# A change to a kernel

A Trainium2 kernel in raw Bass. Each change is traced through the code before it is run; then its result is given, and at the end why.

## The inputs

From the reference program:

~~~python
D_MODEL = 1024
BATCH = 1
SEQ = 128
DEPTH = 2
DEC_BATCH = 1
DEC_SEQ = 256
PAST_LEN = 128
GRID_W = 64
N_HEADS = 4
DK = D_MODEL // 8
DV = D_MODEL // 4
DK_TOT = N_HEADS * DK
DV_TOT = N_HEADS * DV
GATE_RANK = 16
GATE_TAU = 16.0
CHUNK = 64
N_GLA = (DEPTH + 1) // 2
N_MLSTM = DEPTH // 2
GLA_IN = 2 * DK_TOT + 2 * DV_TOT + 2 * GATE_RANK
MLSTM_IN = 2 * DK_TOT + 2 * DV_TOT + 4 * N_HEADS
N_GROUPS = 4
EXPERTS_PER_GROUP = 8
N_EXPERTS = N_GROUPS * EXPERTS_PER_GROUP
D_EXPERT = D_MODEL // 4
TOP_K_IN_GROUP = 2
DN_ALPHA = (2.0 * DEPTH) ** 0.25
DN_BETA = (8.0 * DEPTH) ** -0.25
LN_EPS = 1e-5
kernel_name = "hybrid_gla_mlstm_hmoe_diffusion_step"
F32 = jnp.float32
~~~

The reference program's inputs, by name, type and shape:

~~~text
x_prompt: float32 [1, 128, 1024]
x_sample: float32 [1, 256, 1024]
state_gla_S: float32 [1, 1, 2, 4, 128, 256]
state_mlstm_C: float32 [1, 1, 2, 4, 128, 256]
state_mlstm_n: float32 [1, 1, 2, 4, 128]
state_mlstm_m: float32 [1, 1, 2, 4]
c: float32 [1, 1024]
c_ctx: float32 [1024]
gla_w_in: float32 [1, 1024, 3104]
gla_w_gate: float32 [1, 2, 16, 512]
gla_b_gate: float32 [1, 2, 512]
gla_norm_g: float32 [1, 1024]
gla_w_out: float32 [1, 1024, 1024]
mlstm_w_in: float32 [1, 1024, 3088]
mlstm_b_gates: float32 [1, 4, 4]
mlstm_norm_g: float32 [1, 1024]
mlstm_w_out: float32 [1, 1024, 1024]
adaln_w: float32 [2, 1024, 6144]
adaln_b: float32 [2, 6144]
ln_g: float32 [2, 2, 1024]
ln_b: float32 [2, 2, 1024]
moe_w_group: float32 [2, 1024, 4]
moe_b_group: float32 [2, 4]
moe_w_expert: float32 [2, 1024, 32]
moe_b_expert: float32 [2, 32]
moe_w_gate: float32 [2, 32, 1024, 256]
moe_w_up: float32 [2, 32, 1024, 256]
moe_w_down: float32 [2, 32, 256, 1024]
~~~

## The kernel

This version passes the check below. Parts that the changes do not touch are left out, as marked.

~~~python
from contextlib import ExitStack
import numpy as np
import concourse.bass as bass
from concourse import mybir
F32 = mybir.dt.float32
BF16 = mybir.dt.bfloat16
I32 = mybir.dt.int32
ALU = mybir.AluOpType
ACT = mybir.ActivationFunctionType
AX = mybir.AxisListType.X
P = 128
D = 1024
KD = D // P
DEPTH = 2
N_CTX, N_LAT = 128, 256
N = N_CTX + N_LAT
NT = N // P
GRID_W = 64
H = 4
DK, DV = 128, 256
MV = DV // P
RANK = 16
TAU = 16.0
CH = 64
NCH = N // CH
NGRP, EPG = 4, 8
NE = NGRP * EPG
DE = 256
FE = DE // P
EPS = 1e-5
ALPHA = (2.0 * DEPTH) ** 0.25
CAP = 64
NS = 2 * N
NSP = NS + CAP
MAXJ = N // CAP - 1
MAXL = (NS - 1) // CAP // 2 * 2 + 2
SC = NS // P
G = 2
PIECE = 2048
CT = 4
MODN = PIECE // CT
MROUNDS = 6 * D // PIECE
BIG = 3.0e38
STREAMS = ((0, 0, N_CTX), (1, N_CTX, N))
G_MOD, G_HEAD, G_OUT, G_EXP = MROUNDS * KD // 3, H, 2, NE
ORDER = []
# ... lines 47 to 53 left out
GROUP = {what: n for n, what in enumerate(ORDER)}
EXP_AT = [GROUP["exp", l, 0] for l in range(DEPTH)]
N_GROUPS = [EXP_AT[l] + NE for l in range(DEPTH)]
MOD_BANK = {(0, 0): 2, (0, 1): 3, (0, 2): 4, (1, 0): 2, (1, 1): 3, (1, 2): 6}
AFTER = ((0, 3), (1, 0), (1, 3))
OUT_W = (256, 128, 128)
OUT_CHUNKS = [(j, c) for j in range(3) for c in range(OUT_W[j] // P)]
OUT_BANK = {2: 6, 3: 7, 4: 2}
N_STATES = 10
CHAIN = {(1, 0): (2, 3, 4, 5), (1, 1): (5, 4, 3, 2), (0, 0): (0, 1), (0, 1): (1, 0)}
def chain_steps(dirs):
    out = []
    for s in range(4):
        for lat, d in CHAIN:
            if d in dirs and s < len(CHAIN[lat, d]):
                out.append((lat, d, s, CHAIN[lat, d][s], (not lat) or s < 3))
    return out
def state_places(l):
    past, out = {}, []
    for dirs in (((0, 1),) if l == 0 else ((0,), (1,))):
        for lat, d, s, n, more in chain_steps(dirs):
            if more:
                out.append((6 + n % 2, past.get(n % 2)))
                past[n % 2] = len(out) - 1
    return out
def is_neg(v):
    return isinstance(v, int) and v < 0
def backbone_step(nc, A, O):
    ctx = ExitStack()
    with ctx:
        def sb(name, shape, dt=F32):
            return ctx.enter_context(nc.sbuf_tensor(name, shape, dt))
        def sem(name):
            return ctx.enter_context(nc.semaphore(name))
        bank = [ctx.enter_context(nc.psum_tensor(f"bank{i}", [P, 512], F32)) for i in range(8)]
        ring = sb("ring", [P, G, 3, PIECE])
# ... lines 90 to 110 left out
        ident = sb("ident", [P, P])
# ... lines 112 to 126 left out
        REGION = 22656
        region = sb("region", [P, REGION])
        taken = {"mix": 0, "moe": 0}
        def part(stage, *dims):
            size = int(np.prod(dims))
            a = taken[stage]
            taken[stage] += size
            assert taken[stage] <= REGION, (stage, taken)
            v = region[:, a:a + size]
            if len(dims) == 2:
                v = v.rearrange("p (a b) -> p a b", a=dims[0])
            if len(dims) == 3:
                v = v.rearrange("p (a b c) -> p a b c", a=dims[0], b=dims[1])
            if len(dims) == 4:
                v = v.rearrange("p (a b c d) -> p a b c d", a=dims[0], b=dims[1], c=dims[2])
            return v
# ... lines 143 to 180 left out
        mfin = sb("mfin", [H, 2])
        xg = part("moe", KD, NSP)
        yg = part("moe", KD, NSP)
        htok = part("moe", NT, D)
        cw = part("moe", SC, N)
        ysl = region[:, 0:SC * D].rearrange("p (a b) -> p a b", a=SC)
        sel = region[:, KD * NSP:KD * NSP + NT * NS].rearrange("p (a b) -> p a b", a=NT)
        pw = zT[:, 0:6, :].rearrange("p a b -> p (a b)").rearrange("p (a b) -> p a b", a=NT)
        htw = hT[:, 0:2, :].rearrange("p a b -> p (a b)")
        sg = part("moe", DE)
        hid = part("moe", DE)
        hidT = part("moe", FE, G * CAP)
        xs = part("moe", KD, G * CAP)
        lgt = part("moe", NT, NGRP + NE)
        R = {n: sb("r_" + n, [P, NT]) for n in ("gmax", "gpm", "gsum", "gw", "m1", "m2", "pm", "dd", "den", "w1", "w2", "s1", "s2")}
        gsc = sb("gsc", [P, NT, NGRP])
        goh = sb("goh", [P, NT, NGRP])
        e4 = part("moe", NT, NGRP, EPG)
        es = part("moe", NT, EPG)
        esc = part("moe", NT, EPG)
        eoh = part("moe", 2, NT, EPG)
        o12 = part("moe", 2, NT, NE)
        mb = sb("mb", [P, NT, NE], BF16)
        cnt = sb("cnt", [P, NE])
        cums = sb("cums", [P, NE])
        offs = sb("offs", [P, NE])
        slt = part("moe", NT, NE)
        offi = sb("offi", [1, NE], I32)
        xrow = [hT[0:1, 2 + i, 0:MAXJ * NE].rearrange("p (a b) -> p a b", a=MAXJ) for i in range(4)]
        xone = hT[0:1, 6, 0:MAXJ * NE]
        xlist = sb("xlist", [1, 2 * MAXL + 1])
        xlisti = sb("xlisti", [1, 2 * MAXL + 1], I32)
        evens = sb("evens", [1, MAXL // 2])
        S = {n: sem(n) for n in (
            "small_in", "c_in", "x_in", "state_in", "consts", "sc_zero", "silu_c", "mod_sb", "mod_cols", "z_norm", "y_ready", "mod_ready", "h_ready",
            "pj_ready", "pj_free", "gates_in", "logit_sb", "gate_sp", "gate_d", "e_ready",
            "scaled", "kt_ready", "kt_sb", "sc_ready", "am_ready", "num_ready", "num_sb", "ds_ready",
            "state_ready", "mean_ready", "cent", "sq_ready", "var_ready", "std_ready", "o_ready", "den_free", "num_cp",
            "fin_state", "yscaled", "z_ready", "lmean", "lcent", "lsq", "lvar", "lstd",
            "rt_ready", "rt_done", "gexp_in", "gexp", "assign", "ranks", "slots", "lists", "pw_ready", "xg_ready",
            "cw_ready", "xs_ready", "gu_ready", "sg_ready", "hid_ready", "ht_ready", "ht_sb", "dn_ready", "ya_done", "yd_done", "ysl_ready",
            "rows_ready", "rows_sb", "exp_in", "exp_out", "colps", "colsb", "y_out", "m_out", "fin_m",
            "dve_step", "act_step", "pool_step", "heads_done", "wgt_in", "wgate_in", "ring_back")}
        out_state = [sem(f"out_state{b}") for b in range(2)]
        used = [sem(f"used{j}") for j in range(3)]
        landed = [[sem(f"landed{u}_{j}") for j in range(3)] for u in range(G)]
        X = [{n: sem(f"x{n}{l}") for n in ("land", "xs", "gu", "sg", "hid", "ht", "hts", "dn", "ya", "yd")} for l in range(DEPTH)]
        SMALL = [(modb[:, :, :], A["modb"]), (lng[:, :, :], A["lng"]), (lnb[:, :, :], A["lnb"]),
                 (hng[:, :, :], A["hng"]), (posr[:, :, :], A["posr"]), (posc[:, :, :], A["posc"]),
                 (wglr[:, :, :], A["wglr"]), (bgate[:, :], A["bgate"]), (wrt[:, :, :, :], A["wrt"]), (brt[:, :, :], A["brt"]),
                 (n0[:, :], A["n0"]), (m0[:, :], A["m0"]), (bgt[:, :], A["bgt"])]
        N_SMALL = 16 * len(SMALL)
        N_CONST = 18
        PJ_HEAD = 2 + NT + MV
        N_PJ_L0 = 1 + 2 * H + H * PJ_HEAD + KD + 2 * NT + 2 * KD + SC + 2 * SC + KD
        PJ_END = [[1 + 2 * H + PJ_HEAD * (h + 1) for h in range(H)],
# ... lines 237 to 239 left out
        def _(sp):
            sp.dma_start(cT[:, :, :], A["cT"]).then_inc(S["c_in"], 16)
            def load(g, src, widths=(PIECE,) * 3):
                for j in range(3):
                    if g >= G:
                        sp.wait_ge(used[j], g - G + 1)
                    sp.dma_start(ring[:, g % G, j, 0:widths[j]], src(j)).then_inc(landed[g % G][j], 16)
            for g, (what, l, n) in enumerate(ORDER):
                if what == "mod":
                    load(g, lambda j: A["w_mod"][(l * G_MOD + n) * 3 + j])
                    if l == 0 and n == 2:
                        sp.dma_start(xT[:, :, :], A["xT"]).then_inc(S["x_in"], 16)
                    if l == 0 and n == G_MOD - 1:
                        sp.dma_start(st0[:, :, :], A["st_gla"]).then_inc(S["state_in"], 16)
                    continue
                if what == "in":
# ... lines 256 to 265 left out
                if l == 0:
                    sp.wait_ge(S["heads_done"], 1)
                    sp.dma_start(st0[:, :, :], A["st_ml"]).then_inc(S["state_in"], 16)
                assert g0 % G == 0
                p0 = l * NE // G
                def bring(i, u, j):
                    sp.dma_start(ring[:, u, j, :], A["w_moe"][bass.ds((l * NE + G * i + u) * 3 + j, 1)].rearrange("a p n -> p (a n)"))\
                      .then_inc(landed[u][j], 16)
                def up_weights(i):
                    for u in range(G):
                        sp.wait_ge(used[0], G * i + (g0 + u - G + 1))
                        bring(i, u, 0)
                    if isinstance(i, int) and i == 0:
                        sp.wait_ge(used[1], g0)
                    else:
                        sp.wait_ge(S["gu_ready"], i + p0)
                    for u in range(G):
                        bring(i, u, 1)
                def down_weights(i):
                    for u in range(G):
                        if isinstance(i, int) and i == 0:
                            sp.wait_ge(used[2], g0 + u - G + 1)
                        else:
                            sp.wait_ge(S["dn_ready"], G * i + (l * NE + u - G + 1))
                        bring(i, u, 2)
                up_weights(0)
                down_weights(0)
                up_weights(1)
                with sp.Fori(2, NE // G) as i:
                    up_weights(i)
                    down_weights(i - 1)
                down_weights(NE // G - 1)
                sp.wait_ge(S["lists"], l + 1)
                n_ext = sp.value_load(xlisti[0:1, 2 * MAXL:2 * MAXL + 1], min_val=0, max_val=MAXL // 2)
                with sp.If(n_ext > 0):
                    sp.wait_ge(S["gu_ready"], p0 + NE // G)
                    sp.wait_ge(S["dn_ready"], (l + 1) * NE)
                    with sp.Fori(0, n_ext) as i:
                        for u in range(G):
                            e = sp.value_load(xlisti[0:1, bass.ds(i * G + u, 1)], min_val=0, max_val=NE - 1)
                            for j in range(3):
                                sp.dma_start(ring[:, u, j, :],
                                             A["w_moe"][bass.ds((e + l * NE) * 3 + j, 1)].rearrange("a p n -> p (a n)"))\
                                  .then_inc(X[l]["land"], 16)
                        sp.wait_ge(X[l]["dn"], i * G + G)
                        sp.sem_inc(S["ring_back"], 1)
            for k in range(0, KD, 2):
                sp.wait_ge(S["y_ready"], k + 2)
                sp.dma_start(O["y"][:, k:k + 2], xT[:, k:k + 2, :]).then_inc(S["y_out"], 16)
            sp.wait_ge(S["y_out"], 16 * KD // 2)
        @block.gpsimd
        def _(pool):
            steps = [0]
            def own(ins):
                steps[0] += 1
                ins.then_inc(S["pool_step"], 1)
                pool.wait_ge(S["pool_step"], steps[0])
# ... lines 323 to 386 left out
        def _(pe):
            n_pj = [0]
            def pj():
                n = n_pj[0]
                n_pj[0] += 1
                if n >= 2:
                    pe.wait_ge(S["pj_free"], n - 1)
                return bank[n % 2]
            read_pieces = []
            def mm(out, lhsT, rhs, start, stop):
                ins = pe.matmul(out, lhsT, rhs, start=start, stop=stop, skip_group_check=True)
                if read_pieces and start and not stop:
                    ins.then_inc(used[read_pieces.pop()], 1)
                return ins
            n_ds = [0]
            def piece(gg, j):
                pe.wait_ge(landed[gg % G][j], 16 * (gg // G + 1))
                return ring[:, gg % G, j, :]
            def mod_piece(l, i):
                r, k = divmod(i, KD)
                w = piece(GROUP["mod", l, i // 3], i % 3).rearrange("p (c n) -> p c n", c=CT)
                b = bank[MOD_BANK[l, r]]
                for c in range(CT):
                    ins = pe.matmul(b[c * P // CT:(c + 1) * P // CT, :], scT[:, k, :], w[:, c, :],
                                    start=k == 0, stop=k == KD - 1, skip_group_check=True)
                    if c == 0 and read_pieces:
                        ins.then_inc(used[read_pieces.pop()], 1)
                ins.then_inc(used[i % 3], 1)
            def mod_turn(l, r):
                pe.wait_ge(S["mod_sb"], l * MROUNDS + r + 1)
                b = bank[MOD_BANK[l, r]]
                for c in range(MODN // P):
                    ins = pe.transpose(b[:, c * P:(c + 1) * P], modrow[:, c * P:(c + 1) * P], ident[:, :])
                ins.then_inc(S["mod_cols"], 1)
# ... lines 421 to 442 left out
            def project(l, h, n):
                project_half(l, h, 2 * n)
                project_half(l, h, 2 * n + 1)
            def head_mean(l, h):
                n = l * H + h
                pe.wait_ge(S["num_sb"], n + 1)
                for m in range(MV):
                    ins = mm(bank[4][:, 0:N], ones_v[:, :], num[:, m, :], m == 0, m == MV - 1)
                ins.then_inc(S["mean_ready"], 1)
            def head_var(l, h):
                n = l * H + h
                pe.wait_ge(S["sq_ready"], n + 1)
                if n >= 1:
                    pe.wait_ge(S["std_ready"], n)
                for m in range(MV):
                    ins = mm(bank[4][:, 0:N], ones_v[:, :], nsq[:, m, :], m == 0, m == MV - 1)
                ins.then_inc(S["var_ready"], 1)
            def attend_gla(h):
# ... lines 461 to 498 left out
                for x, (lat, d, s, n, more) in enumerate(steps):
# ... lines 500 to 512 left out
                    if more:
# ... lines 514 to 517 left out
                        mm(bank[bk][:, 0:DV], ktok[q, d, n // 2, :], vt[q, b, n // 2, :],
                           True, True).then_inc(S["ds_ready"], 1)
                        n_ds[0] += 1
                        made[lat, d, s] = n_ds[0]
                    if x == len(steps) - 1:
                        ins.then_inc(S["num_ready"], 1)
            def attend_mlstm(h):
# ... lines 525 to 538 left out
                for d in range(2):
                    for r in (wrow, einr, mir):
                        o = pj()
                        mm(o[:, 0:N], rowsel[:, h, :], r[0:H, d, :], True, True).then_inc(S["pj_ready"], 1)
                if h >= 1:
                    head_mean(1, h - 1)
# ... lines 545 to 549 left out
                for d in range(2):
# ... lines 551 to 570 left out
                    for x, (lat, d, s, n, more) in enumerate(steps):
# ... lines 572 to 582 left out
                        if more:
# ... lines 584 to 589 left out
                            mm(bank[bk][:, 0:DV], kw, vt[q, b, n // 2, :],
                               True, True).then_inc(S["ds_ready"], 1)
                            n_ds[0] += 1
                            made[lat, d, s] = n_ds[0]
# ... lines 594 to 596 left out
            def out_products(l, c, heads):
                q, (j, at) = c // len(OUT_CHUNKS), OUT_CHUNKS[c % len(OUT_CHUNKS)]
                w = piece(GROUP["out", l, q], j)[:, 0:OUT_W[j] * KD].rearrange("p (k n) -> p k n", k=KD)
                if 0 in heads:
                    if c in OUT_BANK:
                        n_pj[0] += 1
                        out_banks[c] = bank[OUT_BANK[c]]
                    else:
                        out_banks[c] = pj()
                for k in range(MV * heads[0], MV * heads[-1] + MV):
                    ins = mm(out_banks[c][:, 0:N], w[:, k, at * P:(at + 1) * P], oT[:, k, :], k == 0, k == KD - 1)
                return ins
            def finish_heads(l):
                begun = 0
                pe.wait_ge(S["o_ready"], (l + 1) * H - 1)
                pe.wait_ge(S["state_ready"], N_STATES * H * (l + 1))
                for step in ((head_mean, 1, head_var, 2) if l == 0 else (2, head_mean, 1, head_var, 2)):
                    if isinstance(step, int):
                        for _ in range(step):
                            out_products(l, begun, list(range(H - 1)))
                            begun += 1
                    else:
                        step(l, H - 1)
                return begun
            def out_projection(l, begun):
                pe.wait_ge(S["o_ready"], (l + 1) * H)
                for c in range(KD):
                    j, at = OUT_CHUNKS[c % len(OUT_CHUNKS)]
                    out_products(l, c, [H - 1] if c < begun else list(range(H))).then_inc(S["pj_ready"], 1)
                    if c >= 1:
                        norm_mean(2 * l, c - 1)
                    if at == OUT_W[j] // P - 1:
                        read_pieces.append(j)
            def norm_mean(x, k):
                pe.wait_ge(S["z_ready"], x * KD + k + 1)
                return mm(bank[4][:, 0:N], ones_d[:, :], zT[:, k, :], k == 0, k == KD - 1)
            def layer_norm(x):
                norm_mean(x, KD - 1).then_inc(S["lmean"], 1)
                for k in range(KD):
                    pe.wait_ge(S["lsq"], x * KD + k + 1)
                    ins = mm(bank[5][:, 0:N], ones_d[:, :], hT[:, k, :], k == 0, k == KD - 1)
                ins.then_inc(S["lvar"], 1)
# ... lines 639 to 660 left out
            def gather(l):
# ... lines 662 to 669 left out
                for c in range(SC):
                    b = pj()
                    for t in range(NT):
                        ins = pe.transpose(b[:, t * P:(t + 1) * P], pw[:, t, c * P:(c + 1) * P], ident[:, :])
                    ins.then_inc(S["pj_ready"], 1)
            def up_half(j, sig=None):
                for k in range(j * KD // 2, (j + 1) * KD // 2):
                    for u in range(G):
                        at = (k - j * KD // 2) * 2 * DE
                        ins = pe.matmul(bank[2][u * CAP:(u + 1) * CAP, :], xs[:, k, u * CAP:(u + 1) * CAP],
                                        ring[:, u, j, at:at + 2 * DE], start=k == 0, stop=k == KD - 1, skip_group_check=True)
                        if sig is not None and k == (j + 1) * KD // 2 - 1:
                            ins.then_inc(sig, 1)
                return ins
            def turn_hidden(sig):
                for f in range(FE):
                    ins = pe.transpose(bank[3][:, f * P:(f + 1) * P], hid[:, f * P:(f + 1) * P], ident[:, :])
                ins.then_inc(sig, 1)
            def down(u, sig):
                w = ring[:, u, 2, :].rearrange("p (f n) -> p f n", f=FE)
                for k in range(KD):
                    for f in range(FE):
                        ins = pe.matmul(bank[4 + u][:, k * CAP:(k + 1) * CAP], w[:, f, k * P:(k + 1) * P],
                                        hidT[:, f, u * CAP:(u + 1) * CAP], start=f == 0, stop=f == FE - 1, skip_group_check=True)
                ins.then_inc(sig, 1)
            def experts(l):
                g0 = EXP_AT[l]
                p0 = l * NE // G
                assert not read_pieces
                at = lambda i: i * 16 + 16 * (g0 // G + 1)
                def up_first(i):
                    pe.wait_ge(S["xs_ready"], i + (p0 + 1))
                    if not (isinstance(i, int) and p0 + i == 0):
                        pe.wait_ge(S["hid_ready"], i + p0)
                    for u in range(G):
                        pe.wait_ge(landed[u][0], at(i))
                    up_half(0, used[0])
                def up_second(i):
                    for u in range(G):
                        pe.wait_ge(landed[u][1], at(i))
                    up_half(1).then_inc(S["gu_ready"], 1)
                def turn_step(i):
                    pe.wait_ge(S["hid_ready"], i + (p0 + 1))
                    pe.sem_inc(used[1], G)
                    turn_hidden(S["ht_ready"])
                def down_step(i):
                    pe.wait_ge(S["ht_sb"], i + (p0 + 1))
                    if not (isinstance(i, int) and p0 + i == 0):
                        pe.wait_ge(S["ya_done"], i + p0)
                        pe.wait_ge(S["yd_done"], i + p0)
                    if not (isinstance(i, int) and i == 0):
                        pe.sem_inc(used[2], G)
                    for u in range(G):
                        pe.wait_ge(landed[u][2], at(i))
                        down(u, S["dn_ready"])
                up_first(0)
                up_second(0)
                up_first(1)
                turn_step(0)
                up_second(1)
                down_step(0)
                with pe.Fori(2, NE // G) as i:
                    up_first(i)
                    turn_step(i - 1)
                    up_second(i)
                    down_step(i - 1)
                turn_step(NE // G - 1)
                down_step(NE // G - 1)
                pe.wait_ge(S["ya_done"], p0 + NE // G)
                pe.wait_ge(S["yd_done"], p0 + NE // G)
                pe.sem_inc(used[2], G)
                pe.wait_ge(S["lists"], l + 1)
                n_ext = pe.value_load(xlisti[0:1, 2 * MAXL:2 * MAXL + 1], min_val=0, max_val=MAXL // 2)
                with pe.If(n_ext > 0):
                    with pe.Fori(0, n_ext) as i:
                        pe.wait_ge(X[l]["xs"], i + 1)
                        pe.wait_ge(X[l]["land"], i * 96 + 96)
                        up_half(0)
                        up_half(1).then_inc(X[l]["gu"], 1)
                        pe.wait_ge(X[l]["hid"], i + 1)
                        turn_hidden(X[l]["ht"])
                        pe.wait_ge(X[l]["hts"], i + 1)
                        for u in range(G):
                            down(u, X[l]["dn"])
                        pe.wait_ge(X[l]["ya"], i + 1)
                        pe.wait_ge(X[l]["yd"], i + 1)
            def combine(l):
                pe.wait_ge(S["cw_ready"], l + 1)
                for c in range(SC):
                    for q in range(2):
                        b = pj()
                        for k in range(4):
                            ins = pe.transpose(b[:, k * P:(k + 1) * P], yg[:, 4 * q + k, c * P:(c + 1) * P], ident[:, :])
                        ins.then_inc(S["pj_ready"], 1)
                        if l == 0 and q == 1:
                            mod_piece(1, c)
                if l == 0:
                    for i in range(SC, KD):
                        mod_piece(1, i)
                pe.wait_ge(S["ysl_ready"], l + 1)
                for k in range(KD):
                    b = pj()
# ... lines 772 to 850 left out
        def _(act):
# ... lines 852 to 859 left out
            def own(ins):
                steps[0] += 1
                ins.then_inc(S["act_step"], 1)
                act.wait_ge(S["act_step"], steps[0])
            def pj():
                n_pj[0] += 1
                act.wait_ge(S["pj_ready"], n_pj[0])
                return bank[(n_pj[0] - 1) % 2]
            def free(ins):
                ins.then_inc(S["pj_free"], 1)
# ... lines 870 to 885 left out
            def head_square(l, h):
                act.wait_ge(S["cent"], l * H + h + 1)
                f(nsq[:, :, :], num[:, :, :], ACT.Square).then_inc(S["sq_ready"], 1)
            def head_std(l, h):
                act.wait_ge(S["var_ready"], l * H + h + 1)
                if l * H + h >= 1:
                    act.wait_ge(S["o_ready"], l * H + h)
                f(rs, bank[4][:, 0:N], ACT.Sqrt, bias=epst[:, 0:1]).then_inc(S["std_ready"], 1)
            def attend_gla(h):
                for d in range(2):
                    act.wait_ge(S["kt_ready"], 2 * h + d + 1)
                    if h >= 1:
                        act.wait_ge(S["ds_ready"], N_STATES * h)
                    f(ktok[:, d, :, :], bank[7][:, 0:N], ACT.Copy).then_inc(S["kt_sb"], 1)
                if h >= 1:
                    head_square(0, h - 1)
# ... lines 902 to 912 left out
            def take_sums(h, d):
                act.wait_ge(S["num_ready"], H + 2 * h + d + 1)
                if h >= 1:
                    act.wait_ge(S["o_ready"], H + h)
                for m in range(MV):
                    ins = f((num, nsq)[d][:, m, :], bank[2 + m][:, 0:N], ACT.Copy)
                ins.then_inc(S["num_cp"], 1)
# ... lines 920 to 968 left out
            def scaled_by_gate(l, x, p):
                act.wait_ge(S["mod_ready"], MROUNDS * l + 2 + x % 2)
                for k in range(KD):
                    b = pj()
                    if x % 2 == 0 and k in OUT_BANK:
                        b = bank[OUT_BANK[k]]
                    for s, a, z in STREAMS:
                        ins = f(zT[:, k, a:z], b[:, a:z], ACT.Copy, scale=mod[:, l, p * KD + k, s:s + 1])
                    ins.then_inc(S["pj_free"], 1)
                    act.wait_ge(S["pj_free"], n_pj[0])
                    act.sem_inc(S["yscaled"], 1)
            for l in range(DEPTH):
# ... lines 981 to 1003 left out
                else:
# ... lines 1005 to 1021 left out
                    f(cols[:, :, :], bank[7][:, 0:12 * H], ACT.Copy)
                    f(dec[:, :, :], bank[7][:, 64:64 + 2 * H * NCH], ACT.Copy).then_inc(S["colsb"], 1)
                    act.wait_ge(S["colsb"], 1)
                for h in range(H):
# ... lines 1026 to 1030 left out
                for t in range(NT):
                    for q in range(2):
                        free(f(htok[:, t, q * 512:(q + 1) * 512], pj()[:, :], ACT.Copy))
                act.wait_ge(S["gexp_in"], 2 * l + 1)
                f(gsc[:, :, :], gsc[:, :, :], ACT.Exp).then_inc(S["gexp"], 1)
# ... lines 1036 to 1038 left out
                for q in range(2):
                    for k in range(KD):
                        free(f(xg[:, k, q * N:(q + 1) * N], pj()[:, 0:N], ACT.Copy))
                act.wait_ge(S["pj_free"], n_pj[0])
                act.sem_inc(S["xg_ready"], 1)
                for c in range(SC):
                    free(f(cw[:, c, :], pj()[:, 0:N], ACT.Copy))
                act.wait_ge(S["pj_free"], n_pj[0])
                act.sem_inc(S["cw_ready"], 1)
                e0 = l * NE
                p0 = l * NE // G
                def gate(i):
                    act.wait_ge(S["gu_ready"], i + (p0 + 1))
                    f(sg, bank[2][:, 0:DE], ACT.Silu).then_inc(S["sg_ready"], 1)
                def keep_hidden(i):
                    act.wait_ge(S["ht_ready"], i + (p0 + 1))
                    f(hidT.rearrange("p a b -> p (a b)"), bank[3][:, 0:FE * P], ACT.Copy).then_inc(S["ht_sb"], 1)
                def place(off):
                    return f(yg[:, :, bass.ds(off, CAP)], bank[4][:, :].rearrange("p (k n) -> p k n", k=KD), ACT.Copy)
                def keep_y(i):
                    off = act.value_load(offi[0:1, bass.ds(i * G, 1)], min_val=0, max_val=NS)
                    act.wait_ge(S["dn_ready"], i * G + (e0 + 1))
                    if not (isinstance(i, int) and p0 + i == 0):
                        act.wait_ge(S["yd_done"], i + p0)
                    place(off).then_inc(S["ya_done"], 1)
                gate(0)
                with act.Fori(1, NE // G) as i:
                    keep_hidden(i - 1)
                    gate(i)
                    keep_y(i - 1)
                keep_hidden(NE // G - 1)
                keep_y(NE // G - 1)
                act.wait_ge(S["lists"], l + 1)
                n_ext = act.value_load(xlisti[0:1, 2 * MAXL:2 * MAXL + 1], min_val=0, max_val=MAXL // 2)
                with act.If(n_ext > 0):
                    act.wait_ge(S["yd_done"], p0 + NE // G)
                    with act.Fori(0, n_ext) as i:
                        off = act.value_load(xlisti[0:1, bass.ds(i * G + MAXL, 1)], min_val=0, max_val=NS)
                        act.wait_ge(X[l]["gu"], i + 1)
                        f(sg, bank[2][:, 0:DE], ACT.Silu).then_inc(X[l]["sg"], 1)
                        act.wait_ge(X[l]["ht"], i + 1)
                        f(hidT.rearrange("p a b -> p (a b)"), bank[3][:, 0:FE * P], ACT.Copy).then_inc(X[l]["hts"], 1)
                        act.wait_ge(X[l]["dn"], i * G + 1)
                        place(off).then_inc(X[l]["ya"], 1)
                        act.wait_ge(X[l]["yd"], i + 1)
                for c in range(SC):
                    for q in range(2):
                        free(f(ysl[:, c, q * 512:(q + 1) * 512], pj()[:, :], ACT.Copy))
                act.wait_ge(S["pj_free"], n_pj[0])
                act.sem_inc(S["ysl_ready"], 1)
                scaled_by_gate(l, 2 * l + 1, 5)
                normalise(2 * l + 1)
        @block.vector
        def _(dve):
            steps = [0]
            def own(ins):
                steps[0] += 1
                ins.then_inc(S["dve_step"], 1)
                dve.wait_ge(S["dve_step"], steps[0])
            def behind(ins):
                steps[0] += 1
                return ins.then_inc(S["dve_step"], 1)
            def catch_up():
                dve.wait_ge(S["dve_step"], steps[0])
            def mod_rows(l, r):
                i = r * KD + KD - 1
                dve.wait_ge(used[i % 3], GROUP["mod", l, i // 3] + 1)
                dve.tensor_copy(modrow[:, :], bank[MOD_BANK[l, r]][:, :]).then_inc(S["mod_sb"], 1)
            def mod_columns(l, r):
                n = l * MROUNDS + r + 1
                dve.wait_ge(S["mod_cols"], n)
                c = slice(r * 2 * KD, (r + 1) * 2 * KD)
                got = bank[MOD_BANK[l, r]][:, :].rearrange("p (b c x) -> p c b x", b=MODN // P, c=CT)[:, :, :, 0:2]
                own(dve.tensor_tensor(mod[:, l, c, :].rearrange("p (c b) s -> p c b s", c=CT), got,
                                      modb[:, l, c].rearrange("p (c b) -> p c b", c=CT).unsqueeze(3).broadcast_to([P, CT, MODN // P, 2]), ALU.add))
                if r != 1:
                    a = (1 if r == 0 else 4) * KD
                    own(dve.tensor_scalar(mod[:, l, a:a + KD, :], mod[:, l, a:a + KD, :], 1.0, None, ALU.add))
                dve.sem_inc(S["mod_ready"], 1)
            def modulate(l, p):
                for k in range(KD):
                    for s, a, z in STREAMS:
                        ins = dve.tensor_scalar(hT[:, k, a:z], xT[:, k, a:z], mod[:, l, (p + 1) * KD + k, s:s + 1],
                                                mod[:, l, p * KD + k, s:s + 1], ALU.mult, ALU.add)
                    ins.then_inc(S["h_ready"], 1)
# ... lines 1124 to 1188 left out
            def head_norm(l, h):
                b = h % 2
                if l == 0:
                    dve.wait_ge(S["num_sb"], h + 1)
                dve.wait_ge(S["mean_ready"], l * H + h + 1)
                for m in range(MV):
                    ins = dve.tensor_tensor(num[:, m, :], num[:, m, :], bank[4][:, 0:N], ALU.subtract)
                ins.then_inc(S["cent"], 1)
            def head_scale(l, h):
                b = h % 2
                dve.wait_ge(S["cent"], l * H + h + 1)
                dve.wait_ge(S["std_ready"], l * H + h + 1)
                own(dve.reciprocal(rs, rs))
                for m in range(MV):
                    behind(dve.scalar_tensor_tensor(out=num[:, m, :], in0=num[:, m, :], scalar=hng[:, l, 2 * h + m:2 * h + m + 1],
                                                    in1=rs, op0=ALU.mult, op1=ALU.mult))
                catch_up()
                for m in range(MV):
                    ins = dve.tensor_tensor(oT[:, 2 * h + m, :], num[:, m, :], rT[:, b, m, :], ALU.mult)
                ins.then_inc(S["o_ready"], 1)
# ... lines 1209 to 1220 left out
            for l in range(DEPTH):
# ... lines 1222 to 1276 left out
                def scale_gla(h, parts):
                    b = h % 2
                    dve.wait_ge(S["pj_free"], PJ_END[0][h] - PJ_HEAD + 2)
                    for part in parts:
                        for d in range(2):
                            for e, src in (((eb, kT), (ec, kT)), ((ea, qT), (ed, qT)))[part]:
                                ins = dve.tensor_tensor(e[:, d * H + h, :], e[:, d * H + h, :], src[:, b, :], ALU.mult)
                    if 1 in parts:
                        ins.then_inc(S["scaled"], 1)
# ... lines 1286 to 1308 left out
                        def between(s):
                            if s == 0 and h >= 1:
                                head_scale(0, h - 1)
                            if s == 1 and h + 1 < H:
                                scale_gla(h + 1, (0,))
# ... lines 1314 to 1336 left out
                            def between(s):
                                if s == 0 and d == 0 and h >= 1:
                                    head_scale(1, h - 1)
# ... lines 1340 to 1361 left out
                def first(onehot, scores, top, pm, w):
                    behind(dve.tensor_reduce(top, scores, AX, ALU.max))
                    catch_up()
                    own(dve.tensor_tensor(onehot, scores, top.unsqueeze(2).broadcast_to([P, NT, w]), ALU.is_equal))
                    own(dve.tensor_tensor(onehot, onehot, ramp[:, EPG - w:EPG].unsqueeze(1).broadcast_to([P, NT, w]), ALU.mult))
                    own(dve.tensor_reduce(pm, onehot, AX, ALU.max))
                    own(dve.tensor_tensor(onehot, onehot, pm.unsqueeze(2).broadcast_to([P, NT, w]), ALU.is_equal))
# ... lines 1369 to 1440 left out
                own(dve.tensor_tensor(start, start, ob(xone[:, 0:NE]), ALU.min))
                own(dve.tensor_scalar(start, start, float(-NS), None, ALU.add))
                for i in range(MAXL):
                    own(dve.scalar_tensor_tensor(out=pos, in0=key, scalar=float(i + 1), in1=eidx[:, :, :], op0=ALU.is_equal, op1=ALU.mult))
                    own(dve.tensor_reduce(xlist[:, i:i + 1], flat(pos), AX, ALU.add))
                    own(dve.scalar_tensor_tensor(out=pos, in0=key, scalar=float(i + 1), in1=start, op0=ALU.is_equal, op1=ALU.mult))
                    own(dve.tensor_reduce(xlist[:, MAXL + i:MAXL + i + 1], flat(pos), AX, ALU.add))
                own(dve.tensor_scalar(xlist[:, MAXL:2 * MAXL], xlist[:, MAXL:2 * MAXL], float(NS), None, ALU.add))
                own(dve.tensor_copy(xlisti[:, :], xlist[:, :]))
                dve.sem_inc(S["lists"], 1)
                e0 = l * NE
                p0 = l * NE // G
                def take(off, u):
                    return dve.tensor_copy(xs[:, :, u * CAP:(u + 1) * CAP], xg[:, :, bass.ds(off, CAP)])
                def bring_x(i):
                    off = [dve.value_load(offi[0:1, bass.ds(i * G + u, 1)], min_val=0, max_val=NS) for u in range(G)]
                    if not (isinstance(i, int) and p0 + i == 0):
                        dve.wait_ge(S["gu_ready"], i + p0)
                    for u in range(G):
                        ins = take(off[u], u)
                    ins.then_inc(S["xs_ready"], 1)
                def hidden():
                    return dve.tensor_tensor(hid, sg, bank[2][:, DE:2 * DE], ALU.mult)
                def keep_hidden(i):
                    dve.wait_ge(S["sg_ready"], i + (p0 + 1))
                    hidden().then_inc(S["hid_ready"], 1)
                def place(off):
                    return dve.tensor_copy(yg[:, :, bass.ds(off, CAP)], bank[5][:, :].rearrange("p (k n) -> p k n", k=KD))
                def keep_y(i):
                    off = dve.value_load(offi[0:1, bass.ds(i * G + 1, 1)], min_val=0, max_val=NS)
                    dve.wait_ge(S["dn_ready"], i * G + (e0 + 2))
                    dve.wait_ge(S["ya_done"], i + (p0 + 1))
                    place(off).then_inc(S["yd_done"], 1)
                dve.wait_ge(S["xg_ready"], l + 1)
                bring_x(0)
                bring_x(1)
                keep_hidden(0)
                with dve.Fori(2, NE // G) as i:
                    bring_x(i)
                    keep_hidden(i - 1)
                    keep_y(i - 2)
                keep_hidden(NE // G - 1)
                keep_y(NE // G - 2)
                keep_y(NE // G - 1)
                n_ext = dve.value_load(xlisti[0:1, 2 * MAXL:2 * MAXL + 1], min_val=0, max_val=MAXL // 2)
                with dve.If(n_ext > 0):
                    with dve.Fori(0, n_ext) as i:
                        off = [dve.value_load(xlisti[0:1, bass.ds(i * G + (MAXL + u), 1)], min_val=0, max_val=NS) for u in range(G)]
                        for u in range(G):
                            ins = take(off[u], u)
                        ins.then_inc(X[l]["xs"], 1)
                        dve.wait_ge(X[l]["sg"], i + 1)
                        hidden().then_inc(X[l]["hid"], 1)
                        dve.wait_ge(X[l]["dn"], i * G + G)
                        dve.wait_ge(X[l]["ya"], i + 1)
                        place(off[1]).then_inc(X[l]["yd"], 1)
                if l == 0:
                    mod_rows(1, 0)
                    mod_columns(1, 0)
                    def mod_next(k):
                        if k == 4:
                            mod_rows(1, 1)
                        if k == KD - 1:
                            mod_columns(1, 1)
# ... lines 1505 to 1509 left out
def kernel(x_prompt, x_sample, state_gla_S, state_mlstm_C, state_mlstm_n, state_mlstm_m, c, c_ctx,
# ... lines 1511 to 1516 left out
    def feat(a):
        a = np.asarray(a)
        a = a.reshape(a.shape[:-1] + (a.shape[-1] // P, P))
        return np.moveaxis(a, -1, 0)
    def rows(a, cols):
        a = np.asarray(a)[:, cols]
        return a.reshape(-1, P, a.shape[1]).transpose(1, 0, 2).reshape(P, -1)
    def tokens(a):
        return np.asarray(a).reshape(-1, KD, P).transpose(2, 1, 0)
# ... lines 1526 to 1547 left out
    def emb(n):
        a = np.arange(n, dtype=np.float32)[:, None] * freqs
        return np.concatenate([np.sin(a), np.cos(a)], -1).reshape(n, KD // 2, P).transpose(2, 1, 0)
    ins = {
        "xT": np.concatenate([tokens(x_prompt[0]), tokens(x_sample[0])], 2),
        "cT": tokens(np.stack([np.asarray(c_ctx), np.asarray(c[0])])),
        "modb": feat(adaln_b),
        "lng": feat(np.asarray(ln_g).reshape(2 * DEPTH, D)),
        "lnb": feat(np.asarray(ln_b).reshape(2 * DEPTH, D)),
# ... lines 1557 to 1574 left out
    ins = {n: np.ascontiguousarray(a) for n, a in ins.items()}
    A = {n: nc.dram_tensor("in_" + n, a.shape, mybir.dt.from_np(a.dtype), kind="ExternalInput").ap() for n, a in ins.items()}
    O = {n: nc.dram_tensor("out_" + n, s, F32, kind="ExternalOutput").ap() for n, s in outs.items()}
# ... lines 1578 to 1583 left out
~~~

## The check

Each version is built for the chip and then run in the instruction-level simulator with its race detector on. The run must end, and the outputs must be finite and agree with the reference within bounds. A version can fail by a data race, a semaphore race, a deadlock, NaN or inf, wrong values, a read of memory that it has not written, or a refusal by the build. The simulator fills memory that was never written with NaN and refuses most reads of bytes that still belong to an earlier tile.

## Change 1, to the kernel above

~~~diff
--- before.py
+++ after.py
@@ -191,6 +191,7 @@
         hid = part("moe", DE)
         hidT = part("moe", FE, G * CAP)
         xs = part("moe", KD, G * CAP)
+        ytok = part("moe", D)
         lgt = part("moe", NT, NGRP + NE)
         R = {n: sb("r_" + n, [P, NT]) for n in ("gmax", "gpm", "gsum", "gw", "m1", "m2", "pm", "dd", "den", "w1", "w2", "s1", "s2")}
         gsc = sb("gsc", [P, NT, NGRP])
@@ -218,7 +219,7 @@
             "state_ready", "mean_ready", "cent", "sq_ready", "var_ready", "std_ready", "o_ready", "den_free", "num_cp",
             "fin_state", "yscaled", "z_ready", "lmean", "lcent", "lsq", "lvar", "lstd",
             "rt_ready", "rt_done", "gexp_in", "gexp", "assign", "ranks", "slots", "lists", "pw_ready", "xg_ready",
-            "cw_ready", "xs_ready", "gu_ready", "sg_ready", "hid_ready", "ht_ready", "ht_sb", "dn_ready", "ya_done", "yd_done", "ysl_ready",
+            "cw_ready", "xs_ready", "gu_ready", "sg_ready", "hid_ready", "ht_ready", "ht_sb", "dn_ready", "yt_a", "yt_d", "yr_ready", "ya_done", "yd_done", "ysl_ready",
             "rows_ready", "rows_sb", "exp_in", "exp_out", "colps", "colsb", "y_out", "m_out", "fin_m",
             "dve_step", "act_step", "pool_step", "heads_done", "wgt_in", "wgate_in", "ring_back")}
         out_state = [sem(f"out_state{b}") for b in range(2)]
@@ -286,7 +287,7 @@
                         if isinstance(i, int) and i == 0:
                             sp.wait_ge(used[2], g0 + u - G + 1)
                         else:
-                            sp.wait_ge(S["dn_ready"], G * i + (l * NE + u - G + 1))
+                            sp.wait_ge(S["dn_ready"], G * i + l * NE)
                         bring(i, u, 2)
                 up_weights(0)
                 down_weights(0)
@@ -692,6 +693,18 @@
                         ins = pe.matmul(bank[4 + u][:, k * CAP:(k + 1) * CAP], w[:, f, k * P:(k + 1) * P],
                                         hidT[:, f, u * CAP:(u + 1) * CAP], start=f == 0, stop=f == FE - 1, skip_group_check=True)
                 ins.then_inc(sig, 1)
+            def down_tokens(sig):
+                for y in range(2):
+                    for f in range(FE):
+                        for u in range(G):
+                            w = ring[:, u, 2, f * D + y * D // 2:f * D + (y + 1) * D // 2]
+                            ins = pe.matmul(bank[4 + y][u * CAP:(u + 1) * CAP, :], hidT[:, f, u * CAP:(u + 1) * CAP], w,
+                                            start=f == 0, stop=f == FE - 1, skip_group_check=True)
+                    ins.then_inc(sig, 1)
+            def turn_y(sig):
+                for k in range(KD):
+                    ins = pe.transpose(bank[6 + k // 4][:, k % 4 * P:(k % 4 + 1) * P], ytok[:, k * P:(k + 1) * P], ident[:, :])
+                ins.then_inc(sig, 1)
             def experts(l):
                 g0 = EXP_AT[l]
                 p0 = l * NE // G
@@ -715,13 +728,19 @@
                 def down_step(i):
                     pe.wait_ge(S["ht_sb"], i + (p0 + 1))
                     if not (isinstance(i, int) and p0 + i == 0):
-                        pe.wait_ge(S["ya_done"], i + p0)
-                        pe.wait_ge(S["yd_done"], i + p0)
-                    if not (isinstance(i, int) and i == 0):
-                        pe.sem_inc(used[2], G)
+                        pe.wait_ge(S["yt_a"], i + p0)
+                        pe.wait_ge(S["yt_d"], i + p0)
                     for u in range(G):
                         pe.wait_ge(landed[u][2], at(i))
-                        down(u, S["dn_ready"])
+                    down_tokens(S["dn_ready"])
+                def turn_down(i):
+                    if not (isinstance(i, int) and p0 + i == 0):
+                        pe.wait_ge(S["ya_done"], i * G + l * NE)
+                        pe.wait_ge(S["yd_done"], i * G + l * NE)
+                    pe.wait_ge(S["yt_a"], i + (p0 + 1))
+                    pe.wait_ge(S["yt_d"], i + (p0 + 1))
+                    pe.sem_inc(used[2], G)
+                    turn_y(S["yr_ready"])
                 up_first(0)
                 up_second(0)
                 up_first(1)
@@ -731,13 +750,15 @@
                 with pe.Fori(2, NE // G) as i:
                     up_first(i)
                     turn_step(i - 1)
+                    turn_down(i - 2)
                     up_second(i)
                     down_step(i - 1)
                 turn_step(NE // G - 1)
+                turn_down(NE // G - 2)
                 down_step(NE // G - 1)
-                pe.wait_ge(S["ya_done"], p0 + NE // G)
-                pe.wait_ge(S["yd_done"], p0 + NE // G)
-                pe.sem_inc(used[2], G)
+                turn_down(NE // G - 1)
+                pe.wait_ge(S["ya_done"], (l + 1) * NE)
+                pe.wait_ge(S["yd_done"], (l + 1) * NE)
                 pe.wait_ge(S["lists"], l + 1)
                 n_ext = pe.value_load(xlisti[0:1, 2 * MAXL:2 * MAXL + 1], min_val=0, max_val=MAXL // 2)
                 with pe.If(n_ext > 0):
@@ -1055,23 +1076,36 @@
                     f(hidT.rearrange("p a b -> p (a b)"), bank[3][:, 0:FE * P], ACT.Copy).then_inc(S["ht_sb"], 1)
                 def place(off):
                     return f(yg[:, :, bass.ds(off, CAP)], bank[4][:, :].rearrange("p (k n) -> p k n", k=KD), ACT.Copy)
-                def keep_y(i):
-                    off = act.value_load(offi[0:1, bass.ds(i * G, 1)], min_val=0, max_val=NS)
+                def keep_tokens(i):
                     act.wait_ge(S["dn_ready"], i * G + (e0 + 1))
                     if not (isinstance(i, int) and p0 + i == 0):
-                        act.wait_ge(S["yd_done"], i + p0)
-                    place(off).then_inc(S["ya_done"], 1)
+                        act.wait_ge(S["yr_ready"], i + p0)
+                    f(ytok[:, 0:D // 2], bank[4][:, :], ACT.Copy).then_inc(S["yt_a"], 1)
+                def keep_y(i):
+                    off = [act.value_load(offi[0:1, bass.ds(i * G + u, 1)], min_val=0, max_val=NS) for u in range(G)]
+                    act.wait_ge(S["yr_ready"], i + (p0 + 1))
+                    for u in range(G):
+                        if not (isinstance(i, int) and e0 + i * G + u == 0):
+                            act.wait_ge(S["ya_done"], i * G + (e0 + u))
+                        f(yg[:, 0:KD // 2, bass.ds(off[u], CAP)],
+                                bank[6][:, :].rearrange("p (k n) -> p k n", k=KD // 2)[:, :, u * CAP:(u + 1) * CAP], ACT.Copy).then_inc(S["ya_done"], 1)
                 gate(0)
-                with act.Fori(1, NE // G) as i:
+                keep_hidden(0)
+                gate(1)
+                keep_tokens(0)
+                with act.Fori(2, NE // G) as i:
                     keep_hidden(i - 1)
+                    keep_y(i - 2)
                     gate(i)
-                    keep_y(i - 1)
+                    keep_tokens(i - 1)
                 keep_hidden(NE // G - 1)
+                keep_y(NE // G - 2)
+                keep_tokens(NE // G - 1)
                 keep_y(NE // G - 1)
                 act.wait_ge(S["lists"], l + 1)
                 n_ext = act.value_load(xlisti[0:1, 2 * MAXL:2 * MAXL + 1], min_val=0, max_val=MAXL // 2)
                 with act.If(n_ext > 0):
-                    act.wait_ge(S["yd_done"], p0 + NE // G)
+                    act.wait_ge(S["yd_done"], (l + 1) * NE)
                     with act.Fori(0, n_ext) as i:
                         off = act.value_load(xlisti[0:1, bass.ds(i * G + MAXL, 1)], min_val=0, max_val=NS)
                         act.wait_ge(X[l]["gu"], i + 1)
@@ -1466,11 +1500,19 @@
                     hidden().then_inc(S["hid_ready"], 1)
                 def place(off):
                     return dve.tensor_copy(yg[:, :, bass.ds(off, CAP)], bank[5][:, :].rearrange("p (k n) -> p k n", k=KD))
+                def keep_tokens(i):
+                    dve.wait_ge(S["dn_ready"], i * G + (e0 + 2))
+                    if not (isinstance(i, int) and p0 + i == 0):
+                        dve.wait_ge(S["yr_ready"], i + p0)
+                    dve.tensor_copy(ytok[:, D // 2:D], bank[5][:, :]).then_inc(S["yt_d"], 1)
                 def keep_y(i):
-                    off = dve.value_load(offi[0:1, bass.ds(i * G + 1, 1)], min_val=0, max_val=NS)
-                    dve.wait_ge(S["dn_ready"], i * G + (e0 + 2))
-                    dve.wait_ge(S["ya_done"], i + (p0 + 1))
-                    place(off).then_inc(S["yd_done"], 1)
+                    off = [dve.value_load(offi[0:1, bass.ds(i * G + u, 1)], min_val=0, max_val=NS) for u in range(G)]
+                    dve.wait_ge(S["yr_ready"], i + (p0 + 1))
+                    for u in range(G):
+                        if not (isinstance(i, int) and e0 + i * G + u == 0):
+                            dve.wait_ge(S["yd_done"], i * G + (e0 + u))
+                        dve.tensor_copy(yg[:, KD // 2:KD, bass.ds(off[u], CAP)],
+                                              bank[7][:, :].rearrange("p (k n) -> p k n", k=KD // 2)[:, :, u * CAP:(u + 1) * CAP]).then_inc(S["yd_done"], 1)
                 dve.wait_ge(S["xg_ready"], l + 1)
                 bring_x(0)
                 bring_x(1)
@@ -1478,10 +1520,12 @@
                 with dve.Fori(2, NE // G) as i:
                     bring_x(i)
                     keep_hidden(i - 1)
+                    keep_tokens(i - 2)
                     keep_y(i - 2)
                 keep_hidden(NE // G - 1)
-                keep_y(NE // G - 2)
-                keep_y(NE // G - 1)
+                for i in (NE // G - 2, NE // G - 1):
+                    keep_tokens(i)
+                    keep_y(i)
                 n_ext = dve.value_load(xlisti[0:1, 2 * MAXL:2 * MAXL + 1], min_val=0, max_val=MAXL // 2)
                 with dve.If(n_ext > 0):
                     with dve.Fori(0, n_ext) as i:
~~~

### Trace

1. Hunks in order.
 - `ytok = part("moe", D)` adds 1024 floats per partition before `lgt`, so the later moe parts shift.
 - New semaphores are `yt_a`, `yt_d`, `yr_ready`.
 - SP `down_weights` waits `dn_ready >= G*i + l*NE` for both u.
 - PE gains `down_tokens` (banks 4, 5) and `turn_y` (banks 6, 7). `down_step` now waits on `yt_*`. `turn_down` takes over the `used[2]` increment.
 - PE loop and tail are reordered, and the final waits become `(l + 1) * NE`.
 - ACT gets `keep_tokens` (bank 4) and a new `keep_y` (bank 6), and is unrolled one step further. Its extension wait becomes `(l+1)*NE`.
 - DVE gets `keep_tokens` (bank 5) and a `keep_y` on bank 7.

2. Space. xg 6656, yg 6656, htok 3072, cw 2304, sg+hid+hidT 768 and xs 1024 sum to 20480. ytok takes 20480:21504. lgt 108, e4 96, es 24, esc 24, eoh 48, o12 192 and slt 96 end at 22092. REGION is 22656, in bytes 88368 of 90624, so the assert holds on the printed parts. `sel` and `ysl` use fixed offsets below 8960 and do not move. Whether the shifted `lgt` to `slt`, or ytok, meets a mix buffer still being read (a state output DMA, for example) depends on lines left out. Semaphores: 85 in S, three of them new, plus 2+3+6+20 gives 116, below the 256 on the core, of which some are reserved.

3. Arithmetic of the down product. The ring piece is (f n) with n = 1024, and the new slice is `f * D + y * D // 2`, so f=1, y=1 gives 1536:2048. lhsT is hidT [128, 64], rhs is [128, 512], and out is bank[4+y] on partitions u*64 to u*64+63. Bank 4 thus holds features 0..511 for 128 tokens (u, slot). `turn_y` transposes 128 columns for each k into bank 6 (k 0..3) and bank 7 (k 4..7). The copy views the bank as (k n) with n=128 and takes u*64 onward, into `yg[:, k, off[u]:+64]`. The feature of yg row k remains k*128+p, as in `down`.

4. Are two open groups in one bank a fault? For fixed y the order is f0u0, f0u1, f1u0, f1u1. Both u=0 and u=1 start with `start` true. The Trainium skill's PSUM page gives the zero region as the bank times the quadrants written. u=0 covers quadrants 0 and 1, u=1 covers 2 and 3, so neither clears the other. All 128 partitions are written before the copy. K is 128 for all, so no differing row tiles arise.

5. dn_ready count. Each down step adds 1 after y=0 (last matmul u=1) and 1 after y=1. The Trainium skill's TensorE page says matmuls complete in program order, so ACT's `i*G + e0 + 1` covers all of bank 4, and DVE's +2 covers bank 5. ACT may read bank 4 while bank 5 is written, which is another bank.

6. Ring piece 2. `down_weights(1)` waits dn_ready >= 2, at i=8 it is 16, at i=15 it is 30; for l=1 add 32. Each equals the full count of down steps before i, so both u slots are free. Both are needed because each y half reads both slots, and the new wait covers that.

7. used[2]. Sixteen `turn_down` calls add 2 each: 32 = NE, the old total. Each follows waits on yt_a and yt_d, which follow both dn_ready increments. At the end +30 goes to +32 in `turn_down(15)`, before `turn_y(15)`, which reads no ring byte. The next group's load may start then, harmlessly. The i=0 wait of SP precedes landing of piece 0, hence precedes any of these increments, so no foreign increment meets it.

8. First trips. PE: up 0, up_first 1, turn_step 0, up_second 1, down 0. ACT: gate 0, keep_hidden 0, gate 1, keep_tokens 0 (dn_ready 1). DVE enters i=2: bring_x(2) needs gu_ready 2, keep_hidden(1) needs sg_ready 2, keep_tokens(0) needs dn_ready 2. PE i=2: up_first(2), turn_step(1), turn_down(0) needs yt_a 1 and yt_d 1, both reachable. ACT keep_hidden(1) takes ht_ready 2, keep_y(0) takes yr_ready 1, gate(2) takes gu_ready 3, keep_tokens(1) takes dn_ready 3 after down_step(1). Register-form waits for value 0 here are trivially met.

9. Middle, i=8. PE turn_down(6) needs ya_done and yd_done 12, from keep_y(5) of the i=7 trips, and yt 7. ACT issued keep_tokens(6) at the end of i=7; DVE keep_tokens(6) follows keep_hidden(7), whose sg_ready 8 came from gate(7). down_step(7) needs ht_sb 8 and yt 7. No cycle.

10. Last. After i=15 PE does turn_step(15) (hid_ready 16 from DVE's tail), turn_down(14) (yt 15), down_step(15), turn_down(15) (done counts 30, yt 16). ACT does keep_hidden(15), keep_y(14), keep_tokens(15), keep_y(15); DVE does tokens 14, y 14, tokens 15, y 15. Every wait has an earlier producer. Final counts are 32, matching `(l + 1) * NE`.

11. Overwrites. ytok(i) is written after yr_ready >= i, when turn_y(i-1) has read it. Banks 4/5 are rewritten after yt_a and yt_d >= i. Banks 6/7 are rewritten after both done counts reach 2i. hidT(i) follows ht_ready i+1, issued behind down(i-1). Bank 3 is guarded by ht_sb, bank 2 by hid_ready.

12. Does removing the ACT-DVE alternation break the overlapping 64-slot windows in yg? Within an engine each window waits for the one before: u=0 waits 2i+e0, u=1 one more. ACT owns k 0..3 and DVE k 4..7, so no cross-engine overlap remains. The windows land in expert order in each half.

13. Extension. ACT `place` writes all k, and its `yd_done` wait no longer implies its own ya_done. It also waits X gu, which PE raises only after `wait_ge(S["ya_done"], (l + 1) * NE)`. DVE's place waits X ya. Banks 4 and 5 are free through yt 16 before `down`.

14. Banks 6/7 at the first turn_y: the printed earlier users are OUT_BANK (ACT reads confirmed by pj_free) and states (PE waits state_ready). route's use is left out. Layer-1 mod pieces come in combine, after the done waits. offi is read by ACT later than before. Extra `value_load` registers (ACT 8 per layer against 4, DVE 15 against 12) are a limit on which the Trainium skill does not say.

15. Weighing. No ordering, count or shape fault was found. The riskiest new access is the yg window write split across engines, closed by `act.wait_ge(S["ya_done"], i * G + (e0 + u))` and its DVE twin. Residual doubt lies in the shifted moe parts over unseen mix buffers and in unseen users of banks 6 and 7. The forecast is that the version passes.

Verdict before the run: it passes the check (chance of passing: 83 in 100).

### Result

The version passed the check. It also gave the right result on a Trainium2 chip.

## Why change 1 passed

A near version failed with a data race:

~~~text
RaceCondition: Single-core race (core 0)
WRITE(region) without proper synchronization with prior op WRITE(region) which is DVE instruction #329, but this WRITE is only synchronized with DVE instructions through #328.
Prior Instruction I-5996 : DVE TensorCopy out=[dt.float32@region_set:R[DVE_tmp_6001][[22656, 128], [832, 4], [1, 64]]] in=[dt.float32@bank7_set:[[512, 128], [128, 4], [1, 64]]] 
Current Instruction I-6003 : DVE TensorCopy out=[dt.float32@region_set:R[DVE_tmp_6008][[22656, 128], [832, 4], [1, 64]]] in=[dt.float32@bank7_set+64:[[512, 128], [128, 4], [1, 64]]]  update:S[yd_done]++1
~~~

From that version to this one (the hunks that bear on the fault; 2 others are left out):

~~~diff
--- before.py
+++ after.py
@@ -736,6 +736,6 @@
                 def turn_down(i):
                     if not (isinstance(i, int) and p0 + i == 0):
-                        pe.wait_ge(S["ya_done"], i + p0)
-                        pe.wait_ge(S["yd_done"], i + p0)
+                        pe.wait_ge(S["ya_done"], i * G + l * NE)
+                        pe.wait_ge(S["yd_done"], i * G + l * NE)
                     pe.wait_ge(S["yt_a"], i + (p0 + 1))
                     pe.wait_ge(S["yt_d"], i + (p0 + 1))
@@ -1086,7 +1086,8 @@
                     act.wait_ge(S["yr_ready"], i + (p0 + 1))
                     for u in range(G):
-                        ins = f(yg[:, 0:KD // 2, bass.ds(off[u], CAP)],
-                                bank[6][:, :].rearrange("p (k n) -> p k n", k=KD // 2)[:, :, u * CAP:(u + 1) * CAP], ACT.Copy)
-                    ins.then_inc(S["ya_done"], 1)
+                        if not (isinstance(i, int) and e0 + i * G + u == 0):
+                            act.wait_ge(S["ya_done"], i * G + (e0 + u))
+                        f(yg[:, 0:KD // 2, bass.ds(off[u], CAP)],
+                                bank[6][:, :].rearrange("p (k n) -> p k n", k=KD // 2)[:, :, u * CAP:(u + 1) * CAP], ACT.Copy).then_inc(S["ya_done"], 1)
                 gate(0)
                 keep_hidden(0)
@@ -1509,7 +1510,8 @@
                     dve.wait_ge(S["yr_ready"], i + (p0 + 1))
                     for u in range(G):
-                        ins = dve.tensor_copy(yg[:, KD // 2:KD, bass.ds(off[u], CAP)],
-                                              bank[7][:, :].rearrange("p (k n) -> p k n", k=KD // 2)[:, :, u * CAP:(u + 1) * CAP])
-                    ins.then_inc(S["yd_done"], 1)
+                        if not (isinstance(i, int) and e0 + i * G + u == 0):
+                            dve.wait_ge(S["yd_done"], i * G + (e0 + u))
+                        dve.tensor_copy(yg[:, KD // 2:KD, bass.ds(off[u], CAP)],
+                                              bank[7][:, :].rearrange("p (k n) -> p k n", k=KD // 2)[:, :, u * CAP:(u + 1) * CAP]).then_inc(S["yd_done"], 1)
                 dve.wait_ge(S["xg_ready"], l + 1)
                 bring_x(0)
~~~

The riskiest place is `yg`. Each expert's copy writes a fixed 64-slot window at a register offset `off[u]`, and the windows can overlap. The later expert must therefore land last. The old code ordered the windows by alternating engines: ACT waited for `yd_done`, DVE for `ya_done`. The change gives ACT rows 0 to 3 and DVE rows 4 to 7, so each engine now writes consecutive windows itself and issue order alone is not enough.

The near version waited for nothing between u=0 and u=1 and incremented only once, after the loop. Its message names two DVE copies into `region`. I-5996 reads `bank7` and carries no update; I-6003 reads `bank7_set+64` and carries `S[yd_done]++1`. The second was synchronized only through #328, while the first was #329.

Here every copy increments, and `dve.wait_ge(S["yd_done"], i * G + (e0 + u))` holds each copy until the one before has completed. For i=8 in layer 0 the waits are 16 and 17. ACT has the same form with `ya_done`; its unprotected form is a likely second race, not named by the message. The counts read by `turn_down` become `i * G + l * NE` to match.

The deciding rule behind the message: a write on ACT or DVE over that engine's own prior write needs a wait or an explicit drain. The Vector page measures only read-after-write as unsafe without a semaphore.

The trace in hindsight. The forecast was right. Step 12 decided it: it asked whether dropping the ACT-DVE alternation exposes overlapping windows and closed that with the per-copy waits, which are the lines the near version lacks. Steps 5, 6, 9 and 10 hold on recount: dn_ready 16 and 30, done counts 12 and 30, final 32. Step 2's 22092 floats and 116 semaphores also hold. Step 14 is incomplete: it names only OUT_BANK and the states as the printed earlier users of banks 6 and 7, but ACT also reads bank 7 in printed lines, for `ktok` in `attend_gla` and for `cols` and `dec`. The omission did not change the outcome. Steps 2 and 14 left doubts resting on omitted lines: mix buffers under the shifted parts and other users of banks 6 and 7; step 14 also left a doubt on the extra `value_load` registers. The pass settles these for the check, and the right result on the chip agrees for the inputs run.

To carry over. When a change moves alternating writes of possibly overlapping register-addressed windows onto one engine, check that each copy increments a semaphore and that the next copy on that engine waits for that count, and that every other reader of the semaphore uses the new scale.
